# A change to a kernel

A Trainium2 kernel in Tile for eight cores. Each change is traced through the code before it is run; then its result is given, and at the end why.

## The inputs

From the reference program:

~~~python
D_MODEL = 1024
BATCH = 1
SEQ = 2048
DEPTH = 1
D_MIX = D_MODEL
A_WIDTH = D_MIX // 2
A_GROUPS = 4
A_CH = A_WIDTH // A_GROUPS
CHUNK = 128
SB_WIDTH = D_MIX - A_WIDTH
SB_HEADS = 8
SB_HEAD_DIM = SB_WIDTH // SB_HEADS
QBLK = 128
IN_WIDTH = 2 * A_WIDTH + 3 * SB_WIDTH
MEM_LEN = 256
X_HEADS = 4
X_HEAD_DIM = D_MODEL // X_HEADS
N_GROUPS = 4
EXPERTS_PER_GROUP = 8
N_EXPERTS = N_GROUPS * EXPERTS_PER_GROUP
TOP_K = 2
D_EXPERT = D_MODEL // 2
MOE_BLOCK = 128
EPS = 1e-6
kernel_name = "hybrid_gmlp_stickbreak_hiermoe_trunk"
_drawn_inputs = setup_float32
def setup_float32(seed: int = 0) -> dict:
    key = jax.random.key(0)
    ks = jax.random.split(key, 32)
    f32 = jnp.float32
    n = lambda k, shape, s: jax.random.normal(k, shape, f32) * s
    gain = lambda k, shape: 1.0 + 0.05 * jax.random.normal(k, shape, f32)
    L, D = DEPTH, D_MODEL
    return {
        "x": jax.random.normal(ks[0], (BATCH, SEQ, D), f32),
        "mem": jax.random.normal(ks[1], (BATCH, MEM_LEN, D), f32),
        "norm_mix": gain(ks[2], (L, D)),
        "w_in": n(ks[3], (L, D, IN_WIDTH), D ** -0.5),
        "v_norm": gain(ks[4], (L, A_GROUPS, A_CH)),
        "w_spatial": n(ks[5], (L, A_GROUPS, CHUNK, CHUNK), CHUNK ** -0.5),
        "b_spatial": gain(ks[6], (L, A_GROUPS, CHUNK)),
        "out_norm_a": gain(ks[7], (L, A_WIDTH)),
        "out_norm_b": gain(ks[8], (L, SB_WIDTH)),
        "w_out": n(ks[9], (L, D_MIX, D), D_MIX ** -0.5),
        "norm_cross": gain(ks[10], (L, D)),
        "norm_mem": gain(ks[11], (L, D)),
        "w_xq": n(ks[12], (L, D, D), D ** -0.5),
        "w_xk": n(ks[13], (L, D, D), D ** -0.5),
        "w_xv": n(ks[14], (L, D, D), D ** -0.5),
        "w_xo": n(ks[15], (L, D, D), D ** -0.5),
        "norm_moe": gain(ks[16], (L, D)),
        "w_group": n(ks[17], (L, D, N_GROUPS), D ** -0.5),
        "b_group": n(ks[18], (L, N_GROUPS), 0.01),
        "w_router": n(ks[19], (L, D, N_EXPERTS), D ** -0.5),
        "b_router": n(ks[20], (L, N_EXPERTS), 0.01),
        "w1": n(ks[21], (L, N_EXPERTS, D, D_EXPERT), D ** -0.5),
        "w3": n(ks[22], (L, N_EXPERTS, D, D_EXPERT), D ** -0.5),
        "w2": n(ks[23], (L, N_EXPERTS, D_EXPERT, D), D_EXPERT ** -0.5),
        "norm_final": gain(ks[24], (D,)),
    }
def setup_float32(seed=0):
    import zlib
    import numpy as np
    out = dict(_drawn_inputs(seed))
    spreads = {}
    factors = {'norm_cross': 5.245,
     'norm_mem': 4.79,
     'b_group': 33.108,
     'b_router': 33.081,
     'norm_moe': 5.006}
    for name, (base, spread) in spreads.items():
        noise = np.random.default_rng([zlib.crc32(name.encode()), seed]).standard_normal(out[name].shape)
        drawn = base * np.exp(spread * noise) if base else spread * noise
        out[name] = __import__('jax').numpy.asarray(drawn.astype(out[name].dtype))
    for name, factor in factors.items():
        out[name] = (out[name] * factor).astype(out[name].dtype)
    return out
def setup_inputs():
    return {k: jnp.asarray(v).astype(jnp.bfloat16) for k, v in setup_float32(0).items()}
~~~

## The kernel

This version passes the check below. Parts that the changes do not touch are left out, as marked.

~~~python
import numpy as np
from contextlib import ExitStack
import ml_dtypes
# ... lines 4 to 9 stand in the diff
    tile_mesh_einops_device,
)
BF = mybir.dt.bfloat16
F32 = mybir.dt.float32
F16 = mybir.dt.float16
U32 = mybir.dt.uint32
AF = mybir.ActivationFunctionType
OP = mybir.AluOpType
AX = mybir.AxisListType
G8 = [list(range(8))]
EPS = 1e-6
# ... lines 21 to 26 stand in the diff
def _consts():
    i = np.arange(128)
    eye = np.eye(128, dtype=np.float32)
    maskneg = np.where(i[None, :] >= i[:, None], -1.0e6, 0.0).astype(np.float32)
    ustrict = (i[:, None] < i[None, :]).astype(np.float32)
    ones = np.ones((128, 128), np.float32)
    dshift = (i[:, None] == i[None, :] - 1).astype(np.float32) - eye
    ecarry = np.zeros((128, 128), np.float32)
    ecarry[127, 0] = 1.0
# ... lines 36 to 42 stand in the diff
    nc = tc.nc
    pid = nc.partition_id()
    out = outs[0]
    mm = nc.tensor.matmul
    vec, act, pool = nc.vector, nc.scalar, nc.gpsimd
    es = ExitStack()
    const = es.enter_context(tc.sbuf_pool(name="const", bufs=1))
    psum = es.enter_context(tc.psum_pool(name="psum", bufs=2))
    small = es.enter_context(tc.sbuf_pool(name="small", bufs=2))
    midb = es.enter_context(tc.sbuf_pool(name="midb", bufs=1))
    slots = es.enter_context(tc.sbuf_pool(name="slots", bufs=1, reuse_waits="tile"))
    def ps_z(dt=F32, n=1024):
        return psum.tile([128, n], dt, name="z", tag="z")
    def ps_tp(dt=F32):
        return psum.tile([128, 512 if dt == F32 else 1024], dt, name="tp", tag="tp")
    def ps_acc():
        return psum.tile([128, 512], F32, name="acc", tag="acc")
    def slot(name, tag, pl=None):
        return (pl or slots).tile([128, 8, D], BF, name=name, tag=tag)
    def brow(pl, name, src, n):
        t = pl.tile([128, n], BF, name=name)
        nc.sync.dma_start(t[:], src.to_broadcast([128, n]))
        return t
    attn = ExitStack()
    at = attn.enter_context(tc.sbuf_pool(name="attn", bufs=1))
    gm = ExitStack()
    gp = gm.enter_context(tc.sbuf_pool(name="gmlp", bufs=1))
    early = ExitStack()
    ep = early.enter_context(tc.sbuf_pool(name="early", bufs=1))
    xo = midb.tile([128, 2, D], BF, name="xo")
    memt = gp.tile([128, 2, D], BF, name="memt")
    wqkv = ep.tile([128, 8, 192], BF, name="wqkv")
# ... lines 75 to 81 stand in the diff
    for j in range(3):
        nc.sync.dma_start(
            wqkv[:, :, 64 * j : 64 * j + 64],
            ins["w_in"][0, :, bass.ds(pid * 64 + (1024 + 512 * j), 64)].rearrange("(k p) c -> p k c", p=128),
        )
    grow = ep.tile([16, 128], BF, name="grow")
    nc.sync.dma_start(grow[0:8, :], ins["norm_mix"][0, :].rearrange("(a b) -> a b", a=8))
# ... lines 89 to 95 stand in the diff
    idh = const.tile([128, 128], F16, name="idh")
# ... lines 97 to 103 stand in the diff
        t = small.tile([128, 16], F32, name="rstd_t")
        vec.tensor_scalar(t[:, 0:width], ss_ap, 1.0 / n, EPS, op0=OP.mult, op1=OP.add)
        pool.tensor_tensor(out_ap, t[:, 0:width], mhalf[:, 0:width], op=OP.pow)
    xT = [gp.tile([128, 8, 128], BF, name=f"xT{t}") for t in range(2)]
    junk = gp.tile([128, D], BF, name="junk")
    st4 = small.tile([128, 4], F32, name="st4")
    rr4 = small.tile([128, 4], F32, name="rr4")
    xg = [ep.tile([128, 8, 8, 128], BF, name=f"xg{t}") for t in range(2)]
    rs = ep.tile([128, 8, 2], F32, name="rs")
    for t in range(2):
        tp = ps_tp(BF)
        for k in range(8):
            nc.tensor.transpose(tp[:, k * 128 : k * 128 + 128], xo[:, t, k * 128 : k * 128 + 128], idb)
        vec.tensor_copy(xT[t][:].rearrange("p k n -> p (k n)"), tp[:])
    for t in range(2):
        act.activation(junk[:], xo[:, t], AF.Square, accum_out=st4[:, t : t + 1])
    for t in range(2):
        act.activation(junk[:], memt[:, t], AF.Square, accum_out=st4[:, 2 + t : 3 + t])
    rstd(rr4[:, 0:2], st4[:, 0:2], D, 2)
    rstd(rr4[:, 2:4], st4[:, 2:4], D, 2)
    AGP = "R p f -> S p R f"
    with tc.collective(replica_groups=G8, shared_outs=[xg[0][:], rs[:], xg[1][:]], sems=3) as cc:
        flat = lambda a: a[:].rearrange("p r k n -> p r (k n)")
        i0 = cc.remote_dma_broadcast_einops(
            flat(xg[0]), xT[0][:].rearrange("p k n -> p (k n)"), remote_sem=cc.sems[0], repeat=AGP
        )
        i1 = cc.remote_dma_broadcast_einops(rs[:], rr4[:, 0:2], remote_sem=cc.sems[1], repeat=AGP)
        i2 = cc.remote_dma_broadcast_einops(
            flat(xg[1]), xT[1][:].rearrange("p k n -> p (k n)"), remote_sem=cc.sems[2], repeat=AGP
        )
        cc.wait_inc(cc.sems[0], i0, acquire=[xg[0][:]])
        cc.wait_inc(cc.sems[1], i1, acquire=[rs[:]])
        cc.wait_inc(cc.sems[2], i2, acquire=[xg[1][:]])
    gtp = ps_tp(BF)
    nc.tensor.transpose(gtp[:, 0:12], grow[0:12, :], idb[0:12, 0:12])
    gT = const.tile([128, 12], F32, name="gT")
    vec.tensor_copy(gT[:], gtp[:, 0:12])
    qa = at.tile([128, S], F16, name="qa")
    ka = at.tile([128, S], F16, name="ka")
    kl = at.tile([128, S], F16, name="kl")
    v2 = at.tile([128, 16, 128], F16, name="v2")
    dv2 = at.tile([128, 16, 128], F16, name="dv2")
    yb = midb.tile([128, 16, 64], F32, name="yb")
    ybr = midb.tile([128, 8, 128], F32, name="ybr")
    yTh = midb.tile([128, 8, 256], BF, name="yTh")
    yTl = midb.tile([128, 8, 256], F16, name="yTl")
    kv = midb.tile([128, 8, 1024], F16, name="kv")
# ... lines 151 to 205 left out
    def attention(aw):
        P = []
# ... lines 208 to 214 left out
        def A(p):
# ... lines 216 to 228 left out
        def B(i):
            p = P[i]
            w = p["w"]
            tt = aw.tile([128, 1024], F32, name="tt", bufs=4)
# ... lines 233 to 238 left out
        def C(p, i):
            w = p["w"]
            nb = w // 128
# ... lines 242 to 245 left out
                nc.tensor.transpose(ph[:, j * 128 : j * 128 + 128], hv(p["tt"][:, j * 128 : j * 128 + 128]), idb)
            act.copy(th[:, 0:w], ph[:, 0:w])
            pl = ps_tp(F16)
# ... lines 249 to 293 left out
        act.activation(o, src, AF.Square, accum_out=st[:, c0 : c0 + 1])
    def row_rstd(srcs, n, junk, tag):
        st = small.tile([128, 4], F32, name="st_" + tag)
        rr = small.tile([128, 4], F32, name="rr_" + tag)
        for j, s_ in enumerate(srcs):
            sumsq(s_, st, j, junk)
        rstd(rr[:, 0 : len(srcs)], st[:, 0 : len(srcs)], n, len(srcs))
        return rr
    def split_T(src, lo, hi_dst, lo_dst, n=8, lo_eng=None, ev=(None, None)):
# ... lines 303 to 355 left out
    def gmlp(gp):
# ... lines 357 to 360 left out
        for t in range(2):
            ts_ = slice(t * 128, t * 128 + 128)
            for n in range(2):
                ns = slice(n * 512, n * 512 + 512)
# ... lines 365 to 406 left out
        for t in range(2):
            ya.append(gp.tile([128, 512], F32, name=f"ya{t}", tag=f"vl{t}x", bufs=1))
# ... lines 409 to 427 left out
        for t in range(2):
            ts_ = slice(t * 128, t * 128 + 128)
            tph, tpl = ps_tp(BF), ps_tp(F16)
            for k in range(4):
                ks = slice(k * 128, k * 128 + 128)
                nc.tensor.transpose(tph[:, ks], hv(ya[t][:, ks]), idb)
            for k in range(4):
                ks = slice(k * 128, k * 128 + 128)
                nc.tensor.transpose(tpl[:, ks], vl[t][:, ks], idh[:])
            act.copy(yTh[:, 0:4, ts_], tph[:, 0:512].rearrange("p (k m) -> p k m", k=4))
            vec.tensor_copy(yTl[:, 0:4, ts_], tpl[:, 0:512].rearrange("p (k m) -> p k m", k=4))
            yield
    def zipgen(main, other):
        alive = True
        for _ in main:
            if alive:
                alive = next(other, 0) is None
        while alive:
            alive = next(other, 0) is None
# ... lines 447 to 452 left out
    vec.tensor_tensor(w32[:], wqkv[:], gT[:, 0:8].unsqueeze(2).to_broadcast([128, 8, 192]), op=OP.mult)
    act.copy(wh[:], w32[:])
    vec.tensor_tensor(wl[:], w32[:], wh[:], op=OP.subtract)
    for _ in mk:
        pass
    for t, h in ((0, 0), (0, 1), (1, 0), (1, 1)):
        for _ in stage_a(t, h):
            pass
        if (t, h) == (0, 0):
            dep = xg[1][0:1, 0, 0, 0:1]
            act.copy(g_mix[0:1, 0:1], dep)
            nc.sync.dma_start(g_mix[:], ins["norm_mix"][0:1, :].to_broadcast([128, D]))
            load_late(wuv, ins["w_in"][0, :, 0:1024], dep)
            act.copy(wsn[0:1, 0, 0:1], dep)
            nc.sync.dma_start(wsn[:], ins["w_spatial"][0].rearrange("g t s -> t g s"))
            nc.sync.dma_start(g_vn[:], ins["v_norm"][0:1].rearrange("o g c -> o (g c)").to_broadcast([128, 512]))
            nc.sync.dma_start(g_oa[:], ins["out_norm_a"][0:1, :].to_broadcast([128, 512]))
            load_late(wo, ins["w_out"][0], dep)
    h1T()
    for c in range(4):
        delta_v(c)
    tile_mesh_allgather_device(tc, kv[:], kvs[:].rearrange("p a b -> p (a b)"), AGP, replica_groups=G8)
# ... lines 475 to 486 stand in the diff
        zipgen(attention(aw), gmlp(aw))
    if dbg:
        dbg("yb", yb[:])
    tile_mesh_alltoall_device(tc, ybr[:], yb[:].rearrange("p (s t) d -> p s (t d)", s=8), replica_groups=G8)
    awx.close()
    wxq = wxq_box[0]
    gm.close()
    attn.close()
    slots2 = es.enter_context(tc.sbuf_pool(name="slots2", bufs=1, reuse_waits="tile"))
    mid = es.enter_context(tc.sbuf_pool(name="mid", bufs=1, reuse_waits="tile"))
    cst = ExitStack()
    cp = cst.enter_context(tc.sbuf_pool(name="cp", bufs=1, reuse_waits="tile"))
    wxo = slot("wxo", "s2", slots2)
    g_ob = brow(cp, "g_ob", ins["out_norm_b"][0:1, :], 512)
    g_cr = brow(cp, "g_cr", ins["norm_cross"][0:1, :], D)
    g_moe = brow(cp, "g_moe", ins["norm_moe"][0:1, :], D)
    g_fin = brow(mid, "g_fin", ins["norm_final"][:].unsqueeze(0), D)
    wr = cp.tile([128, 8, 36], BF, name="wr")
    nc.sync.dma_start(wr[:, :, 0:4], ins["w_group"][0].rearrange("(k p) c -> p k c", p=128))
    nc.sync.dma_start(wr[:, :, 4:36], ins["w_router"][0].rearrange("(k p) c -> p k c", p=128))
    br = cp.tile([128, 36], BF, name="br")
    nc.sync.dma_start(br[:, 0:4], ins["b_group"][0:1, :].to_broadcast([128, 4]))
# ... lines 509 to 523 stand in the diff
            w2s[g + j] = t[:, j]
    T2 = range(2)
    tsl = [slice(t * 128, t * 128 + 128) for t in T2]
    lo = [cp.tile([128, D], F16, name=f"lo{t}") for t in T2]
    nat = [cp.tile([128, D], F32, name=f"nat{t}") for t in T2]
    aTh = cp.tile([128, 8, 256], BF, name="aTh")
    aTl = cp.tile([128, 8, 256], F16, name="aTl")
    x1 = cp.tile([128, 2, D], F32, name="x1")
    x2 = mid.tile([128, 2, D], F32, name="x2")
    h3b = mid.tile([128, 2, D], BF, name="h3b")
    def proj_mm(p, hi, lw, w, t, k0, k1):
        for k in range(k0, k1):
            for n in range(2):
                ns = slice(n * 512, n * 512 + 512)
                mm(p[:, ns], hi[:, k, tsl[t]], w[:, k, ns], start=(k == 0), stop=False)
                mm(p[:, ns], lw[:, k, tsl[t]], w[:, k, ns], start=False, stop=(k == 7))
    po = []
    for t in T2:
        p = ps_z()
        proj_mm(p, yTh, yTl, wo, t, 0, 4)
        po.append(p)
    for t in T2:
        src = ybr[:, :, t * 64 : t * 64 + 64]
        rr = row_rstd([src], 512, lo[t], "yb%d" % t)
        vec.scalar_tensor_tensor(
            nat[t][:, 0:512].rearrange("p (h d) -> p h d", h=8),
            src,
            rr[:, 0:1],
            g_ob[:].rearrange("p (h d) -> p h d", h=8),
            op0=OP.mult,
            op1=OP.mult,
        )
        if t == 0:
            load_late(wxo, ins["w_xo"][0], ybr[0:1, 0, 0:1])
            load_w13(0, "s3", slots2)
            load_w13(1, "s4", slots2)
            load_w13(2, "s5", slots2)
        split_T(nat[t][:, 0:512], lo[t], yTh[:, 4:8, tsl[t]], yTl[:, 4:8, tsl[t]], n=4)
    for t in T2:
        proj_mm(po[t], yTh, yTl, wo, t, 4, 8)
# ... lines 564 to 570 stand in the diff
    ql = [cp.tile([128, D], F16, name=f"ql{t}") for t in T2]
    for t in T2:
        split_T(nat[t][:], lo[t], aTh[:, :, tsl[t]], aTl[:, :, tsl[t]])
    for t in T2:
        p = ps_z()
        for j in range(8):
            js = slice(j * 128, j * 128 + 128)
            for k in range(8):
                mm(p[:, js], wxq[:, k, js], aTh[:, k, tsl[t]], start=(k == 0), stop=False)
# ... lines 580 to 586 stand in the diff
            o = sp[:, h * 256 : h * 256 + 256]
            for c in range(2):
                j = 2 * h + c
                js = slice(j * 128, j * 128 + 128)
# ... lines 591 to 593 left out
        mxs = small.tile([128, 4], F32, name="mxs")
        sm = small.tile([128, 4], F32, name="sm")
        vec.reduce_max(mxs[:], sp[:].rearrange("p (h m) -> p h m", h=4), axis=AX.X)
        vec.tensor_scalar(mxs[:], mxs[:], -0.0625, None, op0=OP.mult)
        for h in range(4):
            hs = slice(h * 256, h * 256 + 256)
            act.activation(nat[t][:, hs], sp[:, hs], AF.Exp, bias=mxs[:, h : h + 1], scale=0.0625, accum_out=sm[:, h : h + 1])
        vec.reciprocal(sm[:], sm[:])
        vec.tensor_tensor(
            nat[t][:].rearrange("p (h m) -> p h m", h=4),
            nat[t][:].rearrange("p (h m) -> p h m", h=4),
            sm[:].unsqueeze(2).to_broadcast([128, 4, 256]),
            op=OP.mult,
        )
    for t in T2:
        split_T(nat[t][:], lo[t], aTh[:, :, tsl[t]], aTl[:, :, tsl[t]])
    for t in T2:
        p = ps_z()
        for j in range(8):
            js = slice(j * 128, j * 128 + 128)
# ... lines 614 to 620 left out
        act.copy(qh[t][:], p[:])
        vec.tensor_tensor(ql[t][:], p[:], qh[t][:], op=OP.subtract)
    H = nc.dram_tensor("Hall", [8, 2, 128, D], BF)
    ria = mid.tile([128, 8, 8], F32, name="ria")
    ri = mid.tile([128, 2, 4], F32, name="ri")
    for t in T2:
        p = ps_z()
        for k in range(8):
            ks = slice(k * 128, k * 128 + 128)
            for n in range(2):
                ns = slice(n * 512, n * 512 + 512)
                mm(p[:, ns], qh[t][:, ks], wxo[:, k, ns], start=(k == 0), stop=False)
                mm(p[:, ns], ql[t][:, ks], wxo[:, k, ns], start=False, stop=(k == 7))
        vec.tensor_tensor(x2[:, t], p[:], x1[:, t], op=OP.add)
# ... lines 635 to 641 stand in the diff
    vec.memset(lg[:], -1e30)
    for t in T2:
        split_T(nat[t][:], lo[t], aTh[:, :, tsl[t]], aTl[:, :, tsl[t]])
        p = ps_acc()
        for k in range(8):
            mm(p[:, 0:36], aTh[:, k, tsl[t]], wr[:, k], start=(k == 0), stop=False)
            mm(p[:, 0:36], aTl[:, k, tsl[t]], wr[:, k], start=False, stop=(k == 7))
        vec.tensor_tensor(lg[:, t, 0:4], p[:, 0:4], br[:, 0:4], op=OP.add)
        vec.tensor_tensor(lg[:, t, 8:40], p[:, 4:36], br[:, 4:36], op=OP.add)
# ... lines 651 to 714 stand in the diff
        for t in T2:
            cc.wait_inc(cc.sems[t], incs[t], acquire=[Hp[t]])
        cc.wait_inc(cc.sems[2], inc, acquire=[ria[:]])
# ... lines 718 to 866 stand in the diff
~~~

## The check

Each version is built for the chip and then run in the instruction-level simulator with its race detector on. The run must end, and the outputs must be finite and agree with the reference within bounds. A version can fail by a data race, a semaphore race, a deadlock, NaN or inf, wrong values, a read of memory that it has not written, or a refusal by the build. The simulator fills memory that was never written with NaN and refuses most reads of bytes that still belong to an earlier tile. Tile gives a tile its slot at its first write; tiles of one tag take their slots in the order in which the code first writes them, while other ready work may be reordered; a deadlock over slots is found when the kernel is built.

## Change 1, to the kernel above

~~~diff
--- before.py
+++ after.py
@@ -4,6 +4,7 @@
 import concourse.bass as bass
 import concourse.tile as tile
 from concourse import mybir
+from concourse.libnrt import PhysicalAddress, get_dma_mask_from_physical, logical_to_physical_core_id
 from concourse.kernels.custom_comms.mesh import (
     tile_mesh_allgather_device,
     tile_mesh_alltoall_device,
@@ -21,6 +22,12 @@
 S = 2048
 D = 1024
 CAP = 256
+ARMS = 512
+def _route(arm):
+    rank = arm.logical % 8
+    phys = [logical_to_physical_core_id(arm.logical - rank + r, arm.node_id_4, trn_type="TRN2") for r in range(8)]
+    pa = [PhysicalAddress.from_phys(p) for p in phys]
+    return rank, [(a.pnc, a.rid, get_dma_mask_from_physical(p, phys[0])) for a, p in zip(pa, phys)]
 def input_shard_spec():
     ax = ("core_a", "core_b", "hbm")
     return {"w_xk": (None, None, ax), "w_xv": (None, None, ax)}
@@ -36,7 +43,7 @@
     elast = np.zeros((128, 128), np.float32)
     elast[127, :] = 1.0
     causal_ts = (i[None, :] <= i[:, None]).astype(np.float32)
-    return np.concatenate([eye, ones, maskneg, ustrict, dshift, ecarry, elast, causal_ts], 1).astype(ml_dtypes.bfloat16)
+    return np.concatenate([eye, ones, maskneg, ustrict, dshift, ecarry, elast, causal_ts, ustrict - ones], 1).astype(ml_dtypes.bfloat16)
 def hv(ap):
     return ap.bitcast(BF).rearrange("p (n two) -> p n two", two=2)[:, :, 1]
 def kernel(tc, ins, outs, dbg=None):
@@ -75,7 +82,7 @@
     wxk = gp.tile([128, 8, 128], BF, name="wxk")
     wxv = gp.tile([128, 8, 128], BF, name="wxv")
     ctab = nc.inline_tensor(_consts(), name="ctab")
-    cb = const.tile([128, 8, 128], BF, name="cb")
+    cb = const.tile([128, 9, 128], BF, name="cb")
     nc.sync.dma_start(cb[:, 0:2], ctab[:, 0:256].rearrange("p (a b) -> p a b", a=2))
     for t in range(2):
         nc.sync.dma_start(xo[:, t], ins["x"][0, bass.ds(pid * 256 + t * 128, 128), :])
@@ -89,7 +96,7 @@
     nc.sync.dma_start(grow[8:12, :], ins["b_spatial"][0])
     nc.sync.dma_start(memt[:], ins["mem"][0].rearrange("(t p) d -> p t d", p=128))
     g_mem = brow(gp, "g_mem", ins["norm_mem"][0:1, :], D)
-    nc.sync.dma_start(cb[:, 2:8], ctab[:, 256:1024].rearrange("p (a b) -> p a b", a=6))
+    nc.sync.dma_start(cb[:, 2:9], ctab[:, 256:1152].rearrange("p (a b) -> p a b", a=7))
     nc.sync.dma_start(wxk[:], ins["w_xk"][0].rearrange("(k p) c -> p k c", p=128))
     nc.sync.dma_start(wxv[:], ins["w_xv"][0].rearrange("(k p) c -> p k c", p=128))
     cf = const.tile([128, 2, 128], F32, name="cf")
@@ -97,7 +104,7 @@
     vec.tensor_copy(cf[:], cb[:, 0:2])
     vec.tensor_copy(idh[:], cb[:, 0])
     idf, onesf = cf[:, 0], cf[:, 1]
-    idb, onesb, maskneg, ustr, dsh, ecar, elast, causal_ts = [cb[:, j] for j in range(8)]
+    idb, onesb, maskneg, ustr, dsh, ecar, elast, causal_ts, umone = [cb[:, j] for j in range(9)]
     mhalf = const.tile([128, 64], F32, name="mhalf")
     vec.memset(mhalf[:], -0.5)
     def rstd(out_ap, ss_ap, n, width):
@@ -475,12 +482,12 @@
     early.close()
     awx = ExitStack()
     aw = awx.enter_context(tc.sbuf_pool(name="attw", bufs=2, reuse_waits="tile"))
-    Yd = nc.dram_tensor("Yd", [S, D], BF)
-    Yr = nc.dram_tensor("Yr", [S, D], BF)
+    Yc = nc.dram_tensor("Yc", [1024, D], BF)
+    Yr = nc.dram_tensor("Yr", [1024, D], BF)
     zt = aw.tile([128, 256], BF, name="zt", bufs=1)
     pool.memzero(zt[:])
     nc.sync.dma_start(
-        Yd[:, :].rearrange("(p a) (b d) -> p (a b) d", p=128, b=4), zt[:].unsqueeze(1).to_broadcast([128, 64, 256])
+        Yc[:, :].rearrange("(p a) (b d) -> p (a b) d", p=128, b=4), zt[:].unsqueeze(1).to_broadcast([128, 32, 256])
     )
     E = mybir.EngineType
     with tc.manual_schedule(engines={E.PE, E.Activation, E.DVE, E.Pool}):
@@ -509,15 +516,16 @@
     nc.sync.dma_start(br[:, 4:36], ins["b_router"][0:1, :].to_broadcast([128, 32]))
     w13 = {}
     w2s = {}
-    def load_w13(g, tag, pl):
+    def load_w13(g, tag, pl, dep=None):
         t = pl.tile([128, 2, 8, 512], BF, name=f"w13_{g}", tag=tag)
         e = bass.ds(pid + 8 * g, 1)
-        act.copy(t[0:1, 0, 0, 0:1], ybr[0:1, 0, 0:1])
+        act.copy(t[0:1, 0, 0, 0:1], ybr[0:1, 0, 0:1] if dep is None else dep)
         nc.sync.dma_start(t[:, 0], ins["w1"][0, e].rearrange("o (k p) f -> p (o k) f", p=128))
         nc.sync.dma_start(t[:, 1], ins["w3"][0, e].rearrange("o (k p) f -> p (o k) f", p=128))
         w13[g] = t
     def load_w2(g, tag, pl):
         t = pl.tile([128, 2, 4, D], BF, name=f"w2_{g}", tag=tag)
+        act.copy(t[0:1, 0, 0, 0:1], ybr[0:1, 0, 0:1])
         for j in range(2):
             e = bass.ds(pid + 8 * (g + j), 1)
             nc.sync.dma_start(t[:, j], ins["w2"][0, e].rearrange("o (k p) f -> p (o k) f", p=128))
@@ -564,7 +572,7 @@
         vec.tensor_tensor(x1[:, t], po[t][:], xo[:, t], op=OP.add)
         rr = row_rstd([x1[:, t]], D, lo[t], "cr%d" % t)
         vec.scalar_tensor_tensor(nat[t][:], x1[:, t], rr[:, 0:1], g_cr[:], op0=OP.mult, op1=OP.mult)
-    load_w13(3, "s1", slots)
+    load_w2(0, "s1", slots)
     if dbg:
         dbg("x1", x1[:])
     qh = [cp.tile([128, D], F16, name=f"qh{t}") for t in T2]
@@ -580,7 +588,7 @@
                 mm(p[:, js], wxq[:, k, js], aTl[:, k, tsl[t]], start=False, stop=(k == 7))
         act.copy(qh[t][:], p[:])
         vec.tensor_tensor(ql[t][:], p[:], qh[t][:], op=OP.subtract)
-    load_w2(0, "s0", slots)
+    load_w2(2, "s0", slots)
     for t in T2:
         sp = ps_z()
         for h in range(4):
@@ -635,7 +643,6 @@
         rr = row_rstd([x2[:, t]], D, lo[t], "moe%d" % t)
         vec.scalar_tensor_tensor(nat[t][:], x2[:, t], rr[:, 0:1], g_moe[:], op0=OP.mult, op1=OP.mult)
         act.copy(h3b[:, t], nat[t][:])
-    load_w2(2, "s2", slots2)
     if dbg:
         dbg("x2", x2[:])
     lg = small.tile([128, 2, 40], F32, name="lg")
@@ -651,64 +658,68 @@
     itab = nc.inline_tensor(
         np.concatenate(
             [
-                np.tile(np.arange(32, dtype=np.float32)[None, :], (128, 1)),
-                (np.arange(128)[:, None] + 128 * np.arange(16)[None, :]).astype(np.float32),
+                np.tile(np.arange(32)[None, :], (128, 1)),
+                np.arange(128)[:, None] + 128 * np.arange(16)[None, :],
+                np.tile(128 * (np.arange(16)[None, :] // 2) + 1, (128, 1)),
             ],
             1,
-        ),
+        ).astype(np.float32),
         name="itab",
     )
-    it = const.tile([128, 48], F32, name="it")
-    nc.scalar.dma_start(it[:], itab[:, :])
+    it = mid.tile([128, 64], F32, name="it")
+    nc.sync.dma_start(it[:], itab[:, :])
+    own128 = it[:, 48:64]
     ctb = nc.inline_tensor((np.arange(8)[:, None] + 8 * np.arange(4)[None, :]).astype(np.float32), name="ctb")
-    cv = const.tile([128, 4], F32, name="cv")
-    nc.scalar.dma_start(cv[:], ctb[bass.ds(pid, 1), :].to_broadcast([128, 4]))
-    gix = mid.tile([128, 2, 2], F32, name="gix")
-    for t in range(2):
+    cv = mid.tile([128, 4], F32, name="cv")
+    nc.sync.dma_start(cv[:], ctb[bass.ds(pid, 1), :].to_broadcast([128, 4]))
+    itab2 = nc.inline_tensor(
+        np.concatenate([np.tile(np.arange(128)[None, :], (128, 1)), np.tile((np.arange(64) % 16 > 0)[None, :], (128, 1))], 1).astype(
+            np.float16
+        ),
+        name="itab2",
+    )
+    i2 = mid.tile([128, 192], F16, name="i2")
+    nc.sync.dma_start(i2[:], itab2[:, :])
+    iota128, rst = i2[:, 0:128], i2[:, 128:192]
+    gsel = mid.tile([128, 2], F32, name="gsel")
+    iota32, tid = it[:, 0:32], it[:, 32:48]
+    for t in T2:
         gm8 = small.tile([128, 8], F32, name="gm8")
         gi8 = small.tile([128, 8], U32, name="gi8")
-        gif = small.tile([128, 1], F32, name="gif")
-        nc.vector.max(gm8[:], lg[:, t, 0:8])
-        nc.vector.max_index(gi8[:], gm8[:], lg[:, t, 0:8])
-        nc.vector.tensor_copy(gif[:], gi8[:, 0:1])
+        vec.max(gm8[:], lg[:, t, 0:8])
+        vec.max_index(gi8[:], gm8[:], lg[:, t, 0:8])
+        vec.tensor_copy(gsel[:, t : t + 1], gi8[:, 0:1])
         ng = small.tile([128, 1], F32, name="ng")
         ge = small.tile([128, 8], F32, name="ge")
         gg = small.tile([128, 1], F32, name="gg")
-        nc.vector.tensor_scalar(ng[:], gm8[:, 0:1], -1.0, None, op0=OP.mult)
-        nc.scalar.activation(ge[:, 0:4], lg[:, t, 0:4], AF.Exp, bias=ng[:], accum_out=gg[:])
-        nc.vector.reciprocal(gg[:], gg[:])
         pen = small.tile([128, 4], F32, name="pen")
-        nc.vector.tensor_scalar(pen[:], it[:, 0:4], gif[:], None, op0=OP.is_equal)
-        nc.vector.tensor_scalar(pen[:], pen[:], -1.0, 1e30, op0=OP.add, op1=OP.mult)
+        vec.tensor_scalar(pen[:], iota32[:, 0:4], gsel[:, t : t + 1], None, op0=OP.is_equal)
+        vec.tensor_scalar(ng[:], gm8[:, 0:1], -1.0, None, op0=OP.mult)
+        vec.tensor_scalar(pen[:], pen[:], -1.0, 1e30, op0=OP.add, op1=OP.mult)
+        act.activation(ge[:, 0:4], lg[:, t, 0:4], AF.Exp, bias=ng[:], accum_out=gg[:])
         me = small.tile([128, 4, 8], F32, name="me")
-        nc.vector.tensor_tensor(
+        vec.tensor_tensor(
             me[:], lg[:, t, 8:40].rearrange("p (g e) -> p g e", g=4), pen[:].unsqueeze(2).to_broadcast([128, 4, 8]), op=OP.add
         )
         em8 = small.tile([128, 8], F32, name="em8")
         ei8 = small.tile([128, 8], U32, name="ei8")
         mef = me[:].rearrange("p g e -> p (g e)")
-        nc.vector.max(em8[:], mef)
-        nc.vector.max_index(ei8[:], em8[:], mef)
-        nc.vector.tensor_copy(ri[:, t, 0:2], ei8[:, 0:2])
+        vec.max(em8[:], mef)
         ee = small.tile([128, 1], F32, name="ee")
-        nc.scalar.activation(ee[:], em8[:, 0:1], AF.Exp, bias=em8[:, 1:2], scale=-1.0)
+        act.activation(ee[:], em8[:, 0:1], AF.Exp, bias=em8[:, 1:2], scale=-1.0)
+        vec.max_index(ei8[:], em8[:], mef)
+        vec.reciprocal(gg[:], gg[:])
+        vec.tensor_copy(ri[:, t, 0:2], ei8[:, 0:2])
         e1 = small.tile([128, 1], F32, name="e1")
-        nc.vector.tensor_scalar(e1[:], ee[:], 1.0, None, op0=OP.add)
-        nc.vector.reciprocal(e1[:], e1[:])
-        nc.vector.tensor_tensor(ri[:, t, 2:3], e1[:], gg[:], op=OP.mult)
-        nc.vector.tensor_tensor(ri[:, t, 3:4], ri[:, t, 2:3], ee[:], op=OP.mult)
-        nc.vector.tensor_scalar(gif[:], gif[:], -8.0, None, op0=OP.mult)
-        nc.vector.tensor_scalar(gix[:, t], ri[:, t, 0:2], gif[:], None, op0=OP.add)
-        nc.vector.tensor_scalar(gix[:, t], gix[:, t], 256.0, it[:, 32 + t : 33 + t], op0=OP.mult, op1=OP.add)
-    gixu = mid.tile([128, 2, 2], U32, name="gixu")
-    nc.vector.tensor_copy(gixu[:], gix[:])
+        vec.tensor_scalar(e1[:], ee[:], 1.0, None, op0=OP.add)
+        vec.reciprocal(e1[:], e1[:])
+        vec.tensor_tensor(ri[:, t, 2:3], e1[:], gg[:], op=OP.mult)
+        vec.tensor_tensor(ri[:, t, 3:4], ri[:, t, 2:3], ee[:], op=OP.mult)
     if dbg:
         dbg("ri", ri[:])
     Hp = [H[:, t].rearrange("r p f -> p r f") for t in T2]
     with tc.collective(replica_groups=G8, shared_outs=[Hp[0], Hp[1], ria[:]], sems=3) as cc:
-        incs = [
-            cc.remote_dma_broadcast_einops(Hp[t], h3b[:, t], remote_sem=cc.sems[t], repeat=AGP) for t in T2
-        ]
+        incs = [cc.remote_dma_broadcast_einops(Hp[t], h3b[:, t], remote_sem=cc.sems[t], repeat=AGP) for t in T2]
         inc = cc.remote_dma_broadcast_einops(
             ria[:], ri[:].rearrange("p a b -> p (a b)"), remote_sem=cc.sems[2], repeat=AGP
         )
@@ -718,149 +729,259 @@
     cst.close()
     xp = es.enter_context(tc.sbuf_pool(name="experts", bufs=1, reuse_waits="tile"))
     xw = es.enter_context(tc.sbuf_pool(name="xw", bufs=2, reuse_waits="tile"))
-    tabi = nc.inline_tensor(np.tile(np.arange(4 * CAP, dtype=np.float32)[None, :], (128, 1)), name="tabi")
-    iota = xp.tile([128, 4 * CAP], F16, name="iota")
-    nc.gpsimd.dma_start(iota[:], tabi[:, :])
+    load_w13(3, "s2", slots2, ria[0:1, 0, 0:1])
     R = ria[:].rearrange("p r (t f) -> p (r t) f", t=2)
-    m1 = xp.tile([128, 16, 4], F32, name="m1")
-    m2 = xp.tile([128, 16, 4], F32, name="m2")
-    cvb = cv[:].unsqueeze(1).to_broadcast([128, 16, 4])
-    b4 = lambda i: R[:, :, i : i + 1].to_broadcast([128, 16, 4])
-    nc.vector.tensor_tensor(m1[:], b4(0), cvb, op=OP.is_equal)
-    nc.vector.tensor_tensor(m2[:], b4(1), cvb, op=OP.is_equal)
-    ms = xp.tile([128, 16, 4], F32, name="ms")
-    msb = xp.tile([128, 16, 4], BF, name="msb")
-    nc.vector.tensor_tensor(ms[:], m1[:], m2[:], op=OP.add)
-    nc.vector.tensor_copy(msb[:], ms[:])
-    nc.vector.tensor_tensor(m1[:], m1[:], b4(2), op=OP.mult)
-    nc.vector.tensor_tensor(m2[:], m2[:], b4(3), op=OP.mult)
-    nc.vector.tensor_tensor(m1[:], m1[:], m2[:], op=OP.add)
+    V = [128, 4, 16]
+    cvb = cv[:].unsqueeze(2).to_broadcast(V)
+    rb4 = lambda i: R[:, :, i].unsqueeze(1).to_broadcast(V)
+    m1 = xp.tile(V, BF, name="m1")
+    m2 = xp.tile(V, BF, name="m2")
+    ms = xp.tile(V, BF, name="ms")
+    inc = xp.tile([128, 64], BF, name="inc")
+    msf = ms[:].rearrange("p a b -> p (a b)")
+    vec.tensor_tensor(m1[:], rb4(0), cvb, op=OP.is_equal)
+    vec.tensor_tensor(m2[:], rb4(1), cvb, op=OP.is_equal)
+    vec.tensor_tensor(ms[:], m1[:], m2[:], op=OP.add)
+    vec.tensor_tensor_scan(inc[:], rst, msf, 0.0, op0=OP.mult, op1=OP.add)
+    cnt = ps_acc()
+    mm(cnt[:, 0:64], umone, msf, start=True, stop=False)
+    mm(cnt[:, 0:64], onesb, inc[:], start=False, stop=True)
+    pos = xp.tile(V, F32, name="pos")
+    vec.tensor_copy(pos[:].rearrange("p a b -> p (a b)"), cnt[:, 0:64])
+    Hf = H[:, :, :, :].rearrange("r t p f -> (r t p) f")
     gt = xp.tile([128, 16], F32, name="gt")
-    nc.vector.reduce_sum(gt[:], m1[:], axis=AX.X)
-    pay = xp.tile([128, 16, 4], F16, name="pay")
-    nc.vector.memset(pay[:], 1.0)
-    nc.vector.tensor_copy(pay[:, :, 0], it[:, 32:48])
-    nc.vector.tensor_copy(pay[:, :, 1], gt[:])
-    nc.vector.tensor_tensor(pay[:, :, 2], gt[:], pay[:, :, 1], op=OP.subtract)
-    cnt = ps_acc()
-    msf = msb[:].rearrange("p a b -> p (a b)")
-    mm(cnt[:, 0:64], ustr, msf, start=True, stop=True)
-    mm(cnt[:, 64:128], onesb, msf, start=True, stop=True)
-    tot = xp.tile([128, 2, 16, 4], F32, name="tot")
-    nc.vector.tensor_copy(tot[:].rearrange("p a b c -> p (a b c)"), cnt[:, 0:128])
-    inc = xp.tile([128, 16, 4], F32, name="inc")
-    for g in range(4):
-        nc.vector.tensor_tensor_scan(inc[:, :, g], tot[:, 1, :, g], tot[:, 1, :, g], 0.0, op0=OP.add, op1=OP.bypass)
-    pos = xp.tile([128, 16, 4], F32, name="pos")
-    nc.vector.tensor_tensor(pos[:], inc[:], tot[:, 1], op=OP.subtract)
-    nc.vector.tensor_tensor(pos[:], pos[:], tot[:, 0], op=OP.add)
-    Hf = H[:, :, :, :].rearrange("r t p f -> (r t p) f")
-    def moe_round(shift):
-        lp = xw.tile([128, 16, 4], F32, name="lp")
-        a = xw.tile([128, 16, 4], F32, name="a")
-        if shift is None:
-            nc.vector.tensor_copy(lp[:], pos[:])
-        else:
-            nc.vector.tensor_scalar(lp[:], pos[:], shift, None, op0=OP.subtract)
-        nc.vector.tensor_scalar(a[:], lp[:], float(CAP), None, op0=OP.is_lt)
-        nc.vector.tensor_tensor(a[:], a[:], ms[:], op=OP.mult)
-        if shift is not None:
-            b = xw.tile([128, 16, 4], F32, name="b")
-            nc.vector.tensor_scalar(b[:], lp[:], 0.0, None, op0=OP.is_ge)
-            nc.vector.tensor_tensor(a[:], a[:], b[:], op=OP.mult)
-        for g in range(4):
-            nc.vector.tensor_scalar(lp[:, :, g], lp[:, :, g], float(CAP * g + 1), None, op0=OP.add)
-        nc.vector.tensor_tensor(a[:], a[:], lp[:], op=OP.mult)
-        slot_ = xw.tile([128, 16], F32, name="slot")
-        nc.vector.reduce_sum(slot_[:], a[:], axis=AX.X)
-        nc.vector.tensor_scalar(slot_[:], slot_[:], -1.0, None, op0=OP.add)
-        nb = 4 * CAP // 128
+    pay = xp.tile([128, 16, 3], F16, name="pay")
+    rank = xp.tile([128, 16], F32, name="rank")
+    rk2 = xp.tile([128, 16], F32, name="rk2")
+    def payload():
+        gm = xp.tile(V, F32, name="gm")
+        gn = xp.tile(V, F32, name="gn")
+        msum = xp.tile([128, 16], BF, name="msum")
+        mprev = xp.tile([128, 8, 2], BF, name="mprev")
+        msumf = xp.tile([128, 16], F32, name="msumf")
+        vec.reduce_sum(msumf[:], ms[:].rearrange("p g t -> p t g"), axis=AX.X)
+        vec.tensor_copy(msum[:], msumf[:])
+        vec.memset(mprev[:], 0.0)
+        vec.tensor_copy(mprev[:, :, 1], msum[:].rearrange("p (r t) -> p r t", t=2)[:, :, 0])
+        rp = ps_acc()
+        mm(rp[:, 0:16], ustr, msum[:], start=True, stop=False)
+        mm(rp[:, 0:16], onesb, mprev[:].rearrange("p r t -> p (r t)"), start=False, stop=True)
+        vec.tensor_tensor(gm[:], m1[:], rb4(2), op=OP.mult)
+        vec.tensor_tensor(gn[:], m2[:], rb4(3), op=OP.mult)
+        vec.tensor_tensor(gm[:], gm[:], gn[:], op=OP.add)
+        vec.reduce_sum(gt[:], gm[:].rearrange("p g t -> p t g"), axis=AX.X)
+        vec.tensor_copy(pay[:, :, 0], gt[:])
+        vec.tensor_tensor(pay[:, :, 1], gt[:], pay[:, :, 0], op=OP.subtract)
+        vec.tensor_copy(rank[:], rp[:, 0:16])
+        vec.tensor_tensor(rk2[:], rank[:], own128, op=OP.add)
+        vec.scalar_tensor_tensor(pay[:, :, 2], rank[:], 128.0, rk2[:], op0=OP.is_lt, op1=OP.mult)
+    def dispatch(pos, ms, before_pay=None):
+        pm = xw.tile(V, F32, name="pm", bufs=1)
+        P = xw.tile([128, 16], F32, name="P", bufs=1)
+        hb = xw.tile([128, 16], F32, name="hb", bufs=1)
+        vec.tensor_tensor(pm[:], pos[:], ms[:], op=OP.mult)
+        vec.reduce_sum(P[:], pm[:].rearrange("p g t -> p t g"), axis=AX.X)
+        vec.tensor_scalar(hb[:], P[:], 128.0, -128.0, op0=OP.is_ge, op1=OP.mult)
+        vec.tensor_tensor(P[:], P[:], hb[:], op=OP.add)
+        B = xw.tile([128, 16, 128], F16, name="B", bufs=1)
+        A = xw.tile([128, 16, 4, 2], F16, name="A", bufs=1)
+        A2 = xw.tile(V, F16, name="A2", bufs=1)
+        gt_ = lambda a: a.rearrange("p t g -> p g t")
+        vec.scalar_tensor_tensor(gt_(A[:, :, :, 0]), pos[:], 128.0, ms[:], op0=OP.is_lt, op1=OP.mult)
+        vec.scalar_tensor_tensor(A2[:], pos[:], 256.0, ms[:], op0=OP.is_lt, op1=OP.mult)
+        vec.tensor_tensor(gt_(A[:, :, :, 1]), A2[:], gt_(A[:, :, :, 0]), op=OP.subtract)
+        Aid = xw.tile([128, 16, 8], F16, name="Aid", bufs=1)
+        Af = A[:].rearrange("p t g h -> p t (g h)")
+        vec.tensor_tensor(Aid[:], Af, tid.unsqueeze(2).to_broadcast([128, 16, 8]), op=OP.mult)
         ip = ps_acc()
-        zr = xw.tile([128, 4 * nb], F16, name="zr")
-        vec.memset(zr[:], 0.0)
-        mm(ip[:, 0 : 4 * nb], idh[:], zr[:], start=True, stop=False)
-        for q in range(8):
-            sel = xw.tile([128, 2, 4 * CAP], F16, name="sel", bufs=3)
-            for tt in range(2):
-                t = 2 * q + tt
-                eng = nc.gpsimd if t % 4 == 3 else nc.vector
-                eng.tensor_scalar(sel[:, tt], iota[:], slot_[:, t : t + 1], None, op0=OP.is_equal)
-            for b in range(nb):
-                for tt in range(2):
-                    t = 2 * q + tt
-                    mm(ip[:, b * 4 : b * 4 + 4], sel[:, tt, b * 128 : b * 128 + 128], pay[:, t], start=False, stop=(t == 15 and b == nb - 1))
-        inf = xw.tile([128, nb, 4], F32, name="inf")
-        nc.vector.tensor_copy(inf[:].rearrange("p a b -> p (a b)"), ip[:, 0 : nb * 4])
-        gi = xw.tile([128, nb], U32, name="gi")
-        si = xw.tile([128, nb], U32, name="si")
-        gw = xw.tile([128, nb], F32, name="gw")
-        sf = xw.tile([128, nb], F32, name="sf")
-        nc.vector.tensor_copy(gi[:], inf[:, :, 0])
-        nc.vector.tensor_scalar(sf[:], inf[:, :, 3], -4096.0, 4096.0, op0=OP.mult, op1=OP.add)
-        nc.vector.tensor_tensor(si[:], sf[:], inf[:, :, 0], op=OP.add)
-        nc.vector.tensor_tensor(gw[:], inf[:, :, 1], inf[:, :, 2], op=OP.add)
-        for g in range(4):
+        for t in range(16):
+            vec.tensor_scalar(B[:, t], iota128, P[:, t : t + 1], None, op0=OP.is_equal)
+            mm(ip[:, 0:8], B[:, t], Aid[:, t], start=(t == 0), stop=(t == 15))
+        gi = xw.tile([128, 8], U32, name="gi", bufs=1)
+        vec.tensor_copy(gi[:], ip[:, 0:8])
+        if before_pay:
+            before_pay()
+        Ap = xw.tile([128, 16, 8, 3], F16, name="Ap", bufs=1)
+        vec.tensor_tensor(
+            Ap[:],
+            Af.unsqueeze(3).to_broadcast([128, 16, 8, 3]),
+            pay[:].unsqueeze(2).to_broadcast([128, 16, 8, 3]),
+            op=OP.mult,
+        )
+        ip2 = ps_acc()
+        for t in range(16):
+            mm(ip2[:, 0:24], B[:, t], Ap[:, t].rearrange("p b v -> p (b v)"), start=(t == 0), stop=(t == 15))
+        inf = xw.tile([128, 8, 3], F32, name="inf", bufs=1)
+        vec.tensor_copy(inf[:].rearrange("p a b -> p (a b)"), ip2[:, 0:24])
+        gw = xw.tile([128, 8], F32, name="gw", bufs=1)
+        sf = xw.tile([128, 8], F32, name="sf", bufs=1)
+        si = xw.tile([128, 8], U32, name="si", bufs=1)
+        vec.tensor_tensor(gw[:], inf[:, :, 0], inf[:, :, 1], op=OP.add)
+        vec.tensor_scalar(sf[:], inf[:, :, 2], 0.0, 8193.0, op0=OP.is_equal, op1=OP.mult)
+        vec.tensor_tensor(sf[:], sf[:], inf[:, :, 2], op=OP.add)
+        vec.tensor_scalar(si[:], sf[:], -1.0, None, op0=OP.add)
+        return gi, gw, si
+    def experts(gi, info, dst, bound):
+        xgs = []
+        for blk in range(8):
+            xg_ = xw.tile([128, D], BF, name="xgr", bufs=4)
+            pool.indirect_dma_start(
+                out=xg_[:], out_offset=None, in_=Hf, in_offset=bass.IndirectOffsetOnAxis(ap=gi[:, blk : blk + 1], axis=0)
+            )
+            xgs.append(xg_)
+            if blk % 2 == 0:
+                continue
+            g = blk // 2
             xeT = xw.tile([128, 8, CAP], BF, name="xeT")
-            for b in range(CAP // 128):
-                blk = g * (CAP // 128) + b
-                xg = xw.tile([128, D], BF, name="xg", bufs=4)
-                nc.gpsimd.indirect_dma_start(
-                    out=xg[:], out_offset=None, in_=Hf, in_offset=bass.IndirectOffsetOnAxis(ap=gi[:, blk : blk + 1], axis=0)
-                )
+            for b in range(2):
                 tp = ps_tp(BF)
                 for k in range(8):
-                    nc.tensor.transpose(tp[:, k * 128 : k * 128 + 128], xg[:, k * 128 : k * 128 + 128], idb)
-                nc.vector.tensor_copy(xeT[:, :, b * 128 : b * 128 + 128], tp[:].rearrange("p (k n) -> p k n", k=8))
+                    nc.tensor.transpose(tp[:, k * 128 : k * 128 + 128], xgs[2 * g + b][:, k * 128 : k * 128 + 128], idb)
+                vec.tensor_copy(xeT[:, :, b * 128 : b * 128 + 128], tp[:].rearrange("p (k n) -> p k n", k=8))
             aT = xw.tile([128, 4, CAP], BF, name="aT")
             for f in range(4):
+                fs = slice(f * 128, f * 128 + 128)
                 p = ps_acc()
                 for k in range(8):
-                    mm(p[:, 0:CAP], w13[g][:, 0, k, f * 128 : f * 128 + 128], xeT[:, k], start=(k == 0), stop=(k == 7))
+                    mm(p[:, 0:CAP], w13[g][:, 0, k, fs], xeT[:, k], start=(k == 0), stop=(k == 7))
                 p2 = ps_acc()
                 for k in range(8):
-                    mm(p2[:, 0:CAP], w13[g][:, 1, k, f * 128 : f * 128 + 128], xeT[:, k], start=(k == 0), stop=(k == 7))
+                    mm(p2[:, 0:CAP], w13[g][:, 1, k, fs], xeT[:, k], start=(k == 0), stop=(k == 7))
                 sg = xw.tile([128, CAP], F32, name="sg")
-                nc.scalar.activation(sg[:], p[:, 0:CAP], AF.Silu)
-                nc.vector.tensor_tensor(aT[:, f], p2[:, 0:CAP], sg[:], op=OP.mult)
-            for b in range(CAP // 128):
-                blk = g * (CAP // 128) + b
+                act.activation(sg[:], p[:, 0:CAP], AF.Silu)
+                vec.tensor_tensor(aT[:, f], p2[:, 0:CAP], sg[:], op=OP.mult)
+            if g == 0:
+                gw, si = info()
+            for b in range(2):
+                bk = 2 * g + b
                 yp = ps_z()
                 for n in range(2):
+                    ns = slice(n * 512, n * 512 + 512)
                     for f in range(4):
-                        mm(yp[:, n * 512 : n * 512 + 512], aT[:, f, b * 128 : b * 128 + 128], w2s[g][:, f, n * 512 : n * 512 + 512], start=(f == 0), stop=(f == 3))
-                yo = xw.tile([128, D], BF, name="yo", bufs=3)
-                nc.scalar.activation(yo[:], yp[:], AF.Copy, scale=gw[:, blk : blk + 1])
-                nc.gpsimd.indirect_dma_start(
-                    out=Yd[:, :],
-                    out_offset=bass.IndirectOffsetOnAxis(ap=si[:, blk : blk + 1], axis=0),
+                        mm(yp[:, ns], aT[:, f, b * 128 : b * 128 + 128], w2s[g][:, f, ns], start=(f == 0), stop=(f == 3))
+                yo = xw.tile([128, D], BF, name="yo")
+                act.activation(yo[:, 0:512], yp[:, 0:512], AF.Copy, scale=gw[:, bk : bk + 1])
+                vec.tensor_scalar(yo[:, 512:1024], yp[:, 512:1024], gw[:, bk : bk + 1], None, op0=OP.mult)
+                pool.indirect_dma_start(
+                    out=dst[:, :],
+                    out_offset=bass.IndirectOffsetOnAxis(ap=si[:, bk : bk + 1], axis=0),
                     in_=yo[:],
                     in_offset=None,
-                    bounds_check=S - 1,
+                    bounds_check=bound,
                     oob_is_err=False,
                 )
-    moe_round(None)
-    tile_mesh_alltoall_device(
-        tc, Yr[:, :].flatten(), Yd[:, :].flatten(), "R (S c) -> S (R c)", replica_groups=G8
-    )
-    mo = xp.tile([128, 2, 2, D], BF, name="mo")
-    x3 = x2
+    gix = mid.tile([128, 2, 2], U32, name="gix")
+    gdn = mid.tile([128, 2, 2], U32, name="gdn")
+    flag = mid.tile([128, 1], mybir.dt.int32, name="flag")
+    def return_index():
+        ec = xp.tile([128, 2, 2], F32, name="ec")
+        oh = xp.tile([128, 2, 2, 8], BF, name="oh")
+        s8 = xp.tile([128, 2, 8], BF, name="s8")
+        pr = xp.tile([128, 2, 8], F32, name="pr8")
+        ohp = xp.tile([128, 2, 2, 8], F32, name="ohp")
+        rk = xp.tile([128, 2, 2], F32, name="rk")
+        g2 = gsel[:].unsqueeze(2).to_broadcast([128, 2, 2])
+        vec.scalar_tensor_tensor(ec[:], g2, -8.0, ri[:, :, 0:2], op0=OP.mult, op1=OP.add)
+        vec.tensor_tensor(
+            oh[:],
+            ec[:].unsqueeze(3).to_broadcast([128, 2, 2, 8]),
+            iota32[:, 0:8].unsqueeze(1).unsqueeze(1).to_broadcast([128, 2, 2, 8]),
+            op=OP.is_equal,
+        )
+        vec.tensor_tensor(s8[:], oh[:, :, 0], oh[:, :, 1], op=OP.add)
+        rp = ps_acc()
+        mm(rp[:, 0:16], ustr, s8[:].rearrange("p a b -> p (a b)"), start=True, stop=False)
+        mm(rp[:, 8:16], onesb, s8[:, 0], start=False, stop=True)
+        vec.tensor_copy(pr[:].rearrange("p a b -> p (a b)"), rp[:, 0:16])
+        vec.tensor_tensor(ohp[:], oh[:], pr[:].unsqueeze(2).to_broadcast([128, 2, 2, 8]), op=OP.mult)
+        vec.reduce_sum(rk[:], ohp[:], axis=AX.X)
+        vec.scalar_tensor_tensor(rk[:], ec[:], 128.0, rk[:], op0=OP.mult, op1=OP.add)
+        vec.tensor_scalar(gix[:], rk[:], 1023.0, None, op0=OP.min)
+        vec.scalar_tensor_tensor(
+            gdn[:], ec[:], 256.0, it[:, 32:34].unsqueeze(2).to_broadcast([128, 2, 2]), op0=OP.mult, op1=OP.add
+        )
+        oa_ = xp.tile([128, 16, 32], BF, name="oh_a")
+        ob_ = xp.tile([128, 16, 32], BF, name="oh_b")
+        i32 = iota32.unsqueeze(1).to_broadcast([128, 16, 32])
+        for k, o in ((0, oa_), (1, ob_)):
+            vec.tensor_tensor(o[:], R[:, :, k : k + 1].to_broadcast([128, 16, 32]), i32, op=OP.is_equal)
+        vec.tensor_tensor(oa_[:], oa_[:], ob_[:], op=OP.add)
+        cp_ = ps_acc()
+        mm(cp_[:], onesb, oa_[:].rearrange("p a b -> p (a b)"), start=True, stop=True)
+        cs = xp.tile([128, 16, 32], F32, name="cs")
+        vec.tensor_copy(cs[:].rearrange("p a b -> p (a b)"), cp_[:])
+        ce = xp.tile([128, 32], F32, name="ce")
+        vec.reduce_sum(ce[:], cs[:].rearrange("p t e -> p e t"), axis=AX.X)
+        cw = xp.tile([128, 8, 32], F32, name="cw")
+        c2 = cs[:].rearrange("p (r t) e -> p r t e", t=2)
+        vec.tensor_tensor(cw[:], c2[:, :, 0], c2[:, :, 1], op=OP.add)
+        cq = xp.tile([128, 8, 8], F32, name="cq")
+        vec.reduce_sum(cq[:], cw[:].rearrange("p r (g c) -> p r c g", g=4), axis=AX.X)
+        mx2 = xp.tile([128, 2], F32, name="mx2")
+        vec.reduce_max(mx2[:, 0:1], ce[:], axis=AX.X)
+        vec.reduce_max(mx2[:, 1:2], cq[:].rearrange("p a b -> p (a b)"), axis=AX.X)
+        vec.scalar_tensor_tensor(flag[:], mx2[:, 1:2], 2.0, mx2[:, 0:1], op0=OP.mult, op1=OP.max)
+    got = {}
+    gi, gw, si = dispatch(pos, ms, payload)
+    def info():
+        return_index()
+        return gw, si
+    experts(gi, info, Yc, 1023)
+    tile_mesh_alltoall_device(tc, Yr[:, :].flatten(), Yc[:, :].flatten(), "R (S c) -> S (R c)", replica_groups=G8)
     of = mid.tile([128, 2, D], BF, name="of", tag="h3b")
-    for t in range(2):
+    oa = [slot(f"oa{t}", f"s{3 + t}", slots2) for t in T2]
+    outv = out[0].rearrange("(r t p) d -> p r t d", r=8, t=2)
+    def combine(src, idx, t, x3):
+        mo = xw.tile([128, 2, D], BF, name="mo")
         for j in range(2):
-            nc.gpsimd.indirect_dma_start(
-                out=mo[:, t, j], out_offset=None, in_=Yr[:, :], in_offset=bass.IndirectOffsetOnAxis(ap=gixu[:, t, j : j + 1], axis=0)
+            pool.indirect_dma_start(
+                out=mo[:, j], out_offset=None, in_=src[:, :], in_offset=bass.IndirectOffsetOnAxis(ap=idx[:, t, j : j + 1], axis=0)
             )
-        nc.vector.tensor_tensor(x3[:, t], x2[:, t], mo[:, t, 0], op=OP.add)
-        nc.vector.tensor_tensor(x3[:, t], x3[:, t], mo[:, t, 1], op=OP.add)
-    for t in range(2):
-        rr = row_rstd([x3[:, t]], D, mo[:, t, 0], "fin")
-        vec.scalar_tensor_tensor(of[:, t], x3[:, t], rr[:, 0:1], g_fin[:], op0=OP.mult, op1=OP.mult)
-    oa = [slot(f"oa{j}", f"s{j}") for j in range(2)]
-    for t in range(2):
-        tile_mesh_allgather_device(
-            tc, oa[t][:], of[:, t], "R p f -> S p R f", replica_groups=G8
-        )
+        vec.tensor_tensor(x3, x2[:, t], mo[:, 0], op=OP.add)
+        vec.tensor_tensor(x3, x3, mo[:, 1], op=OP.add)
+        rr = row_rstd([x3], D, mo[:, 0], "fin%d" % t)
+        vec.scalar_tensor_tensor(of[:, t], x3, rr[:, 0:1], g_fin[:], op0=OP.mult, op1=OP.mult)
+    x3 = [xw.tile([128, D], F32, name="x3", tag="xeT") for t in T2]
+    for t in T2:
+        combine(Yr, gix, t, x3[t][:])
+    with tc.collective(replica_groups=G8, shared_outs=[oa[0][:], oa[1][:]], sems=2) as cc:
+        for t in T2:
+            for arm in tc.SwitchCoreId([mybir.EngineType.Pool], n=ARMS):
+                r, peers = _route(arm)
+                cc.remote_dma(
+                    oa[t][:, r], of[:, t], remote_sem=cc.sems[t], pid=peers[0][0], routing_id=peers[0][1], dma_engine_mask=peers[r][2]
+                )
+                if r == 0:
+                    cc.wait_inc(cc.sems[t], sum(bin(m).count("1") for _, _, m in peers), acquire=[oa[t][:]])
+        for t in T2:
+            for arm in tc.SwitchCoreId([mybir.EngineType.SP], n=ARMS):
+                if arm.logical % 8 == 0:
+                    nc.sync.dma_start(outv[:, :, t], oa[t][:])
+    mval = nc.values_load(flag[0:1, 0:1])
+    with tc.If(mval > 256):
+        Yd = nc.dram_tensor("Yd", [S, D], BF)
+        Yq = nc.dram_tensor("Yq", [S, D], BF)
+        zz = xw.tile([128, 256], BF, name="zz", bufs=1)
+        vec.memset(zz[:], 0.0)
         nc.sync.dma_start(
-            out[0].rearrange("(r t p) d -> p r t d", r=8, t=2)[:, :, t], oa[t][:]
-        )
+            Yd[:, :].rearrange("(p a) (b d) -> p (a b) d", p=128, b=4), zz[:].unsqueeze(1).to_broadcast([128, 64, 256])
+        )
+        for g in range(2):
+            load_w13(g, f"s{3 + g}", slots2, zz[0:1, 0:1])
+        vec.tensor_scalar(pay[:, :, 2], tid, 1.0, None, op0=OP.add)
+        for r in range(8):
+            with tc.If(mval > 256 * r):
+                pr_ = xw.tile(V, F32, name="pr_", bufs=1)
+                mr_ = xw.tile(V, BF, name="mr_", bufs=1)
+                vec.tensor_scalar(pr_[:], pos[:], -256.0 * r, None, op0=OP.add)
+                vec.scalar_tensor_tensor(mr_[:], pr_[:], 0.0, ms[:], op0=OP.is_ge, op1=OP.mult)
+                gi_, gw_, si_ = dispatch(pr_, mr_)
+                experts(gi_, lambda: (gw_, si_), Yd, S - 1)
+        tile_mesh_alltoall_device(tc, Yq[:, :].flatten(), Yd[:, :].flatten(), "R (S c) -> S (R c)", replica_groups=G8)
+        oa = [slot(f"ob{t}", f"s{3 + t}", slots2) for t in T2]
+        for t in T2:
+            x3 = xw.tile([128, D], F32, name="x3", tag="xeT")
+            combine(Yq, gdn, t, x3[:])
+            tile_mesh_allgather_device(tc, oa[t][:], of[:, t], AGP, replica_groups=G8)
+            nc.sync.dma_start(outv[:, :, t], oa[t][:])
     es.close()
~~~

### Trace

1. Hunks in order.
 - Imports; `ARMS`; `_route`, giving each arm a rank and, per rank, core id, routing id and DMA mask.
 - `_consts` gains a ninth block `ustrict - ones`; `cb` goes 8 to 9 planes; second load `cb[:, 2:9]`; name `umone`.
 - `Yd`/`Yr` [2048, D] become `Yc`/`Yr` [1024, D]; zero fill 64 to 32.
 - `load_w13` gains `dep`; `load_w2` gains a first write; weights move: w2_0 to s1, w2_2 to s0, w13_3 to s2 of `slots2`.
 - Router: `it` 64 wide, `cv`, `i2`, `gsel` in `mid`.
 - Experts: `m1`, `m2`, `ms` in [128,4,16] order; scan; new `payload`, `dispatch`, `experts`, `return_index`.
 - Tail: `combine`, a gather to rank 0 in core-switched arms, and a fallback under `tc.If(mval > 256)`.

2. Constants. Nine blocks of 128 give 1152 columns; `ctab[:, 256:1152]` is 896 = 7*128, into `cb[:, 2:9]`. Entries of `ustrict - ones` are 0 or -1, exact in BF. `it` is 32+16+16 = 64 columns: 0:32, 32:48 and 48:64 match `iota32`, `tid`, `own128`. `i2` is 128+64 = 192. All are loaded by DMA before being read, under the same names.

3. Do the moved weights have their slots? w2_0 is [128,2,4,1024], 8192 elements, like w13 and `slot`. s1 takes w2_0 where w13_3 stood; s0 takes w2_2 where w2_0 stood. s2 takes w13_3 after `wxo`, whose last reads are the `x2` matmuls, traced earlier. Its first write `act.copy(..., dep)` reads `ria`, which needs the router's `ri`; those activations stand ahead of it on ScalarE, so nothing waits on itself. g = 0..3 all have w13 and w2.

4. Are the positions right? `tensor_tensor_scan` in (g t) order computes `rst*state + msf`; `rst` is 0 at columns 0, 16, 32, 48, so each group restarts. Then `cnt` = (strict prefix - tile total) + inclusive total = exclusive count. For t = 0: prefix - T0 + T0 = prefix. For t = 15: prefix + T0..T14. `inc` is at most 16, exact in BF. Output is F32 in one bank, start then stop. This equals the old `inc - tot + prefix`.

5. Can a token own two slots on one core? `pen` restricts both picks to one group, and experts of a core are pid + 8g, so distinct picks in a group go to distinct cores. So at most one g has `ms` 1, and `reduce_sum` of `pos*ms` is that position. Position 5: P = 5, A half 0. Position 200: P = 72, A half 1. An unselected token has P = 0 but A = 0. Position 256: P = 128 matches no column of `iota128`, and A is 0. Column (g h) = 2g+h is the block `experts` uses. `Aid` holds ids up to 2047, exact in F16.

6. Payload indices. `rank` counts earlier tokens of the same source core: `ustr` over the tile, plus `onesb` over the even tile for the odd one; `mprev` is zeroed first and filled at index 1. Destination for `rank` below 128 is 128*(t//2)+1+rank, at most 1024, exact in F16. An empty slot gives 8193-1 = 8192, above `bound` 1023 and skipped. A real one with `rank` below 128 gives 0..1023. Rank order in `return_index` is the same token order, with `ec*128 + rk`. After the exchange core ec's 128-row block sits at ec*128 of `Yr`. They agree.

7. Could `rp` be miscounted? The first matmul starts columns 0:16, the second adds onto 8:16 without start. The Trainium skill on PSUM has a matmul without `first_mm` add where the bit is set, and the first set it; on the chip, columns 0:8 lacking a stop is harmless, as `last_mm` has no effect.

8. PSUM pressure and collisions. `z` takes 4 banks, `tp` 2, `acc` 2. In `dispatch`, `ip` is copied to `gi` before `payload` asks for `rp`, then `ip2`. In `experts` `info` runs after the f loop at g = 0. No allocation needs a third live `acc`. `yp` is read by ScalarE on 0:512 and VectorE on 512:1024, two different banks, so the collision rule on that same page is not met.

9. Operand legality. GpSimd gets indirect DMAs on SBUF and DRAM only; its `sel` compares are gone. Matmul pairs are F16/F16 or BF/BF. Reductions write F32; `msum` and `gi` are separate copies. Is the scan writing BF a low-precision accumulation? Values are small integers, and no printed line shows a refusal for scans; this remains a modest unknown.

10. Space. `sel` (12288), `iota` (2048) and a third `yo` (2048) leave; `B` is 4096, `Ap` 768, and the counting tiles several KiB. `mo` is 8192 before and after. Growth is small or negative.

11. Tiles `x3`, tag `xeT`: 4096 bytes each as [128,1024] F32, same as 8*256 BF, two buffers, two writers in order. `mo[:, 0]` is overwritten as the square's junk after its add read it; tracked.

12. The last gather. Each arm r sends `of[:, t]` to `oa[t][:, r]` on rank 0, r = 0 included, so all eight planes get bytes. Rank 0 waits on the sum of bit counts of the eight masks, one semaphore per t, matching one count per sending engine. Its `acquire` covers `oa[t]`; the SP arm reads `oa[t]` after that on rank 0 only. Other ranks never read `oa`, so unwritten bytes stay unread. Does `out` on other ranks matter? Their `out` is no longer written on this path; the printed lines do not show which core's output is compared. `_route` exists precisely for a rank-0 destination, but this is the main doubt, with the mask/count convention of `remote_dma`.

13. Slots of `oa`. s3 and s4 held w13_0 and w13_1, last read at g = 0 and 1. Remote arrival before release is governed by `shared_outs` of the collective, as for `xg`.

14. Fallback. `flag` = max(2*source/core count, expert count), from `ria`, which is identical on all cores, so every core takes the same branch and the nested exchange cannot split. Mean expert load is 128 and the source/core mean 64. The old kernel dropped everything beyond 256 and passed, so expert counts fit; a source/core count above 128 would be twice the mean. If taken, rounds shift by 256r, negatives are masked by `mr_`, `pay[:, :, 2]` is token id + 1 up to 2048, exact, `gdn` = ec*256 + local id fits `Yq`, and w13_0/1 are reloaded.

15. Weighing. Index arithmetic, slots, PSUM and constants all close. The riskiest access is `oa[t]` filled by remote writes and read by SP on rank 0; `cc.wait_inc(..., acquire=[oa[t][:]])` with the summed mask counts closes it. Remaining doubt lies in builder conventions and in the other ranks' `out`. The forecast is that it passes.

Verdict before the run: it passes the check (chance of passing: 72 in 100).

### Result

The version passed the check.

## Why change 1 passed

A near version read memory that it had not written, or went out of bounds:

~~~text
concourse.bass_interp.WorkerFailure: Worker process crashed during simulation: 2 (exit code 1), 3 (exit code 1), 5 (exit code 1), 6 (exit code 1), 7 (exit code 1), 8 (exit code 1)
Worker 2 raised RuntimeError: Attempt to read data for sbuf tensor oa0_3736 (id: 388) accessed memory that's potentially conflicting with
- w13_0_2124 (line 520, id: 246)
(The other workers' errors are in this exception's `raised`, and on stderr.)
~~~

From that version to this one:

~~~diff
--- before.py
+++ after.py
@@ -954,5 +954,8 @@
                 if r == 0:
                     cc.wait_inc(cc.sems[t], sum(bin(m).count("1") for _, _, m in peers), acquire=[oa[t][:]])
-            nc.sync.dma_start(outv[:, :, t], oa[t][:])
+        for t in T2:
+            for arm in tc.SwitchCoreId([mybir.EngineType.SP], n=ARMS):
+                if arm.logical % 8 == 0:
+                    nc.sync.dma_start(outv[:, :, t], oa[t][:])
     mval = nc.values_load(flag[0:1, 0:1])
     with tc.If(mval > 256):
~~~

The riskiest place is the last gather. Every core sends `of[:, t]` into `oa[t][:, r]` of rank 0 only, because the `remote_dma` names `peers[0]` as its destination. On the other seven cores the slots under tags s3 and s4 are therefore never written as `oa`; their bytes still belong to `w13_0` and `w13_1`.

What keeps it right is `if arm.logical % 8 == 0:` around `nc.sync.dma_start(outv[:, :, t], oa[t][:])`, inside the `SwitchCoreId` arms for SP. Only rank 0 reads `oa`.

On rank 0, `cc.wait_inc(..., acquire=[oa[t][:]])` declares the sum of the bit counts of the eight masks. By the tools' settled rule this holds no engine; it makes this core's later reads of `oa[t]` wait for that count, and one after the join waits for the largest over the arms. So the store follows all eight arrivals.

The near version issued the store on every core. Its message names workers 2, 3, 5, 6, 7 and 8, and says of worker 2 that a read of `oa0` met bytes of `w13_0`: the unwritten slot on a core that receives nothing. The deciding rule, that the simulator refuses most reads of bytes still owned by an earlier tile, comes from the check and the message.

On a chip. No chip run of this version is shown, and a pass in the simulator leaves that open.

The trace in hindsight. Step 12 decided it: "Other ranks never read `oa`, so unwritten bytes stay unread", which is the very read that the near version made.

Step 3 is true, with one gap: "s1 takes w2_0 where w13_3 stood; s0 takes w2_2 where w2_0 stood" is right, but "g = 0..3 all have w13 and w2" holds only because `load_w2` fills `g + j` for j = 0 and 1; the step did not show this.

Step 14's "The old kernel dropped everything beyond 256 and passed, so expert counts fit" is an inference: a few dropped tokens might also stay within bounds.

The pass settles step 12's doubt over the mask count, and step 9's over the scan, in the build and the simulator; it settles that over the other ranks' `out` only if the fallback did not run. Whether the fallback ran is not shown.

To carry over. When an all-gather becomes a gather to one core, check that every later read of the destination tile is restricted to that core, since elsewhere its slot still holds the earlier tile.
